# A change to a kernel

A Trainium2 kernel in raw Bass for eight cores. Each change is traced through the code before it is run; then its result is given, and at the end why.

## The inputs

From the reference program:

~~~python
D_MODEL = 1024
BATCH = 1
SEQ = 1024
DEPTH = 1
CHUNK = 64
N_MIXERS = 2
N_FOX = (DEPTH + N_MIXERS - 1) // N_MIXERS
N_S5 = DEPTH // N_MIXERS
FOX_HEADS = 16
FOX_HEAD_DIM = 64
FOX_WIDTH = FOX_HEADS * FOX_HEAD_DIM
Q_BLOCK = 128
FORGET_BIAS_INIT = 2.0
S5_WIDTH = D_MODEL
S5_GROUP = 16
S5_GROUPS = S5_WIDTH // S5_GROUP
S5_STATE = 64
DT_MIN = 1e-3
DT_MAX = 1e-1
PLE_DIM = 256
RMS_EPS = 1e-6
NEG_INF = -1e30
kernel_name = "fox_s5_interleaved_sandwich_ple"
~~~

The reference program's inputs, by name, type and shape, before any split over the cores:

~~~text
x: float32 [1, 1024, 1024]
p: float32 [1, 1, 1024, 256]
ln_pre: float32 [1, 1024]
ln_post: float32 [1, 1024]
fox_w_in: float32 [1, 1024, 4112]
fox_b_f: float32 [1, 16]
fox_w_out: float32 [1, 1024, 1024]
s5_w_in: float32 [0, 1024, 2048]
s5_lambda_re: float32 [0, 64, 64]
s5_lambda_im: float32 [0, 64, 64]
s5_log_dt: float32 [0, 64]
s5_b_re: float32 [0, 64, 64, 16]
s5_b_im: float32 [0, 64, 64, 16]
s5_c_re: float32 [0, 64, 16, 64]
s5_c_im: float32 [0, 64, 16, 64]
s5_d: float32 [0, 1024]
s5_w_glu: float32 [0, 1024, 1024]
s5_b_glu: float32 [0, 1024]
s5_w_out: float32 [0, 1024, 1024]
ple_w_proj: float32 [1, 256, 1024]
ple_w_gate: float32 [1, 1024, 1024]
ple_b_gate: float32 [1, 1024]
~~~

## The kernel

This version passes the check below. Parts that the changes do not touch are left out, as marked.

~~~python
from contextlib import ExitStack
import numpy as np
import concourse.bass as bass
from concourse import mybir
from concourse.alu_op_type import AluOpType as ALU
F32 = mybir.dt.float32
F32R = mybir.dt.float32r
ACT = mybir.ActivationFunctionType
CORES = 8
P = 128
D = 1024
T = 1024
KT = D // P
TT = T // P
HEADS = 16
HD = 64
PAIRS = HEADS // 2
OWN = P // CORES
PLE = 256
PK = PLE // P
EPS = 1e-6
NEG = -1e30
BIG = 3e38
HALF = 512
SCALE = HD ** -0.5
MMS = 3
S_HALF = (0, 0, 1)
M_HALF = (0, 1, 0)
CHUNK_HEADS = (5, 5, 6)
HEAD_AT = (0, 5, 10)
CHUNKS = len(CHUNK_HEADS)
CHUNK_W = [n * HD + (HEADS if c == 0 else 0) for c, n in enumerate(CHUNK_HEADS)]
FIRST_COLS, LATER_COLS = slice(0, CHUNK_W[0]), slice(CHUNK_W[0], 2 * CHUNK_W[0])
FIRST_PARTS = (slice(0, 2 * P), slice(2 * P, 4 * P), slice(4 * P, T))
WARM_UP = (13, 5)
FIRST_AT = tuple(part.start // P for part in FIRST_PARTS)
STAGES = 4
BLOCK = 32
ROW_AT = 2 * (TT + 1)
KK = KT // 2
EARLY_END = 2 * KK - 1
UNITS = ([("V", c, i) for c in range(CHUNKS) for i in range(KK)]
         + [(kind, h, i) for kind, h in (("Q", 0), ("Q", 1), ("Z", 0)) for i in range(KK)]
         + [("K", 0, 0)] + [("Z", 1, i) for i in range(KK)]
         + [("K", 1, 0), ("K", 2, 0), ("E", 1, 0), ("K", 3, 0), ("Y", 0, 0), ("K", 4, 0), ("Y", 0, 1), ("K", 5, 0),
            ("K", 6, 0), ("Y", 0, 2), ("K", 7, 0), ("Y", 1, 0), ("Y", 1, 1), ("Y", 1, 2), ("Y", 0, 3), ("Y", 1, 3), ("E", 0, 0)]
         + [("G", h, i) for h in range(2) for i in range(KK)])
UNIT = {u: n for n, u in enumerate(UNITS)}
FIRST_K = UNIT["K", 1, 0]
def unit_width(u):
    kind, c, _ = UNITS[u]
    return 2 * CHUNK_W[c] if kind == "V" else D
FIRST_Q = UNIT["Q", 0, 0]
SPLIT_AT = (["A", "B", "kt1", "pt", "vs"] * len(UNITS))[:FIRST_K]
SPLIT_AT += ["A", "B", "xqt", "A", "w01", "B", "vc0", "A", "B", "vc1", "A", "vc2", "B", "kt0", "A", "x0", "er"]
SPLIT_AT += [f"x{n}" for n in range(1, KT)] + ["w01"]
RAW_AT = [u % 3 if u < FIRST_Q else (0, 1, 2, "lp", "cb")[(u - FIRST_Q) % 5] if u < FIRST_K else 2 if u == FIRST_K
          else "in " + SPLIT_AT[u] for u in range(len(UNITS))]
def prior(places, u):
    before = [w for w in range(u) if places[w] == places[u]]
    return before[-1] if before else None
LO_DVE = [(kind == "V" and n < 2) or (u < FIRST_K and kind in "QZK" and u % 3 != 0)
          or (kind, n, i) in (("E", 0, 0), ("G", 1, 2), ("G", 1, 3)) for u, (kind, n, i) in enumerate(UNITS)]
def valid(kt):
    return P - OWN * kt
TURN_BANK = ((0, 1, 5), (2, 3, 4, 6, 7))
TURN_W = sum(valid(k) for k in TURN_BANK[0])
TURN_AT = {k: (b, sum(valid(j) for j in ks[:i])) for b, ks in enumerate(TURN_BANK) for i, k in enumerate(ks)}
SB, A_BANK, B_BANK = 0, 7, 3
TB = [4] * (HEADS - 1) + [2]
OB = [6] * (HEADS - 1) + [0]
OT = 6
Q_BANK, Z_BANK = (2, 4), (5, 6)
Y_BANK, E_BANK, G_BANK, X1_BANK = (7, 1), (2, 3), (0, 4, 7), (5, 6, 1, 5)
FINISH = (slice(0, HALF), slice(HALF, HALF + HALF // 2), slice(HALF + HALF // 2, D))
QUARTERS = 4
FILL = ([("K", p, h, k) for p in range(PAIRS) for h in range(2) for k in range(KT)]
        + [("Y", 0, h, k) for h in range(2) for k in range(KT - 2)])
LEAD = 4
def order():
    out, at = [], 0
    def fill(n):
        nonlocal at
        for f in FILL[at:at + n]:
            out.append(("fill", *f))
            if f[0] == "K" and f[3] == KT - 1:
                out.append(("k_drain", f[1], f[2]))
        at += n
    def split(*units):
        out.extend(("split", UNIT[u]) for u in units)
    def load(*units):
        out.extend(("load", UNIT[u]) for u in units)
    split(*(("Q", 1, i) for i in range(KK)))
# ... lines 94 to 99 left out
    fill(KT)
    split(("K", 1, 0))
    fill(KT)
    out += [("group", "Z", 1, k) for k in range(KT)] + [("z_gate", 1)]
    out += [("v_split", 0)]
    fill(LEAD)
    early = ([("E", 1, 0)], [("Y", 0, 0)], [("Y", 0, 1)], [], [("Y", 0, 2)], [],
             [("Y", 1, 0), ("Y", 1, 1), ("Y", 1, 2)])
    for pr in range(PAIRS - 1):
        h0, h1 = 2 * pr, 2 * pr + 1
        units = ([("K", pr + 2, 0)] if pr + 2 < PAIRS else []) + early[pr]
        load(*units)
        out += [("logits", pr), ("v_split", h1), ("reduce", pr, 0), ("exp", pr, 0)]
        if pr:
            out += [("o_sum", h0 - 1), ("gate", h0 - 1)]
        out += [("reduce", pr, 1), ("exp", pr, 1), ("bias", pr + 1)]
        fill(4)
        if pr:
            out += [("gate_turn", pr - 1), ("gate_split", pr - 1)]
        fill(1)
        out += [("turn", h0), ("turn_split", h0)]
        split(*units[:2])
        fill(3)
        out += [("weigh", h0), ("fold", h0), ("turn", h1), ("turn_split", h1)]
        out += [("v_split", h1 + 1), ("mask", pr + 1, 0), ("mask", pr + 1, 1)]
        fill(3)
        out += [("o_sum", h0), ("gate", h0)]
        fill(3)
        out += [("weigh", h1), ("fold", h1)]
        fill(2)
        split(*units[2:])
    pr, h0, h1 = PAIRS - 1, HEADS - 2, HEADS - 1
    load(("Y", 0, 3), ("Y", 1, 3), ("E", 0, 0))
    out += [("late_load", 0)]
    load(*(("G", 0, i) for i in range(KK - 1)))
    out += [("late_load", 1)]
    load(("G", 0, KK - 1))
    out += [("late_load", 2)]
    load(*(("G", 1, i) for i in range(KK)))
    out += [("logits", pr), ("v_split", h1)]
    split(("Y", 0, 3), ("Y", 1, 3))
    out += [("reduce", pr, 0), ("exp", pr, 0), ("o_sum", h0 - 1), ("gate", h0 - 1), ("reduce", pr, 1), ("exp", pr, 1)]
    fill(4)
    out += [("gate_turn", pr - 1), ("gate_split", pr - 1)]
    out += [("turn", h0), ("turn_split", h0), ("turn", h1), ("turn_split", h1)]
    fill(1)
    out += [("weigh", h0), ("fold", h0), ("weigh", h1), ("fold", h1)]
    out += [("hi", UNIT["E", 0, 0]), ("p_hi",)]
    split(("G", 0, 0), ("G", 0, 1))
    fill(1)
    out += [("o_sum", h0), ("gate", h0), ("o_sum", h1), ("gate", h1)]
    out += [("p_lo",), ("lo", UNIT["E", 0, 0]), ("root_table",)]
    fill(2)
    out += [("gate_turn", pr), ("gate_split", pr)]
    split(("G", 0, 2))
    out += [("bias_split",)]
    out += [("fill", "Y", 0, n, KT - 2) for n in range(2)] + [("fill", "Y", 0, n, KT - 1) for n in range(2)]
    out += [("post_norm",), ("hi", UNIT["G", 0, 3])] + [("fill", "E", 0, n, k) for k in range(PK) for n in range(2)]
    out += [("x1_sum", 0), ("x1_turn", 0), ("x1_sum", 1), ("x1_turn", 1), ("lo", UNIT["G", 0, 3])]
    out += [("gate_bias", n) for n in range(len(FINISH))]
    for q in range(QUARTERS):
        out += [("x1_split", q)]
        if q + 2 < QUARTERS:
            out += [("x1_sum", q + 2)]
        out += [("group", "G", 0, 2 * q + k) for k in range(2)]
        if q + 2 < QUARTERS:
            out += [("x1_turn", q + 2)]
        if q:
            split(("G", 1, q - 1))
    split(("G", 1, KK - 1))
    out += [("sigmoid_table",), ("finish", 0)]
    for part in (1, 2):
        out += [("group", "G", part, k) for k in range(KT)] + [("finish", part)]
    return out
ORDER = order()
def build(nc, x_t, x_n, xq, xq_t, p_t, mask, w_units, f_bias, g_pre, g_post, b_gate, scratch, rstd_row, out):
    with ExitStack() as ctx:
        def sb(name, shape, dt):
            return ctx.enter_context(nc.sbuf_tensor(name, shape, dt))
        def sem(name):
            return ctx.enter_context(nc.semaphore(name))
        vs = sb("vs", [P, 2, TT, 2, HD], F32R)
        qt = sb("qt", [P, 2, PAIRS, P], F32R)
        cb = sb("cb", [P, 2, T], F32)
        mask_sb = sb("mask_sb", [P, T], F32)
        pt = sb("pt", [P, 2, 2, 2 * TURN_W], F32R)
        sz = sb("sz", [P, D], F32)
        kw = sb("kw", [P, HALF], F32)
        ident = sb("ident", [P, P], F32)
        fold_ident = sb("fold_ident", [P, HD], F32)
        ones = sb("ones", [P, P], F32)
        ones_r = sb("ones_r", [1, P], F32R)
        fl = sb("fl", [P, TT, HEADS], F32)
        oz = sb("oz", [P, P], F32)
# ... lines 194 to 202 left out
        def shared(name, shape):
            with nc.sbuf_tensor(name, shape, F32) as first:
                pass
            return first, sb(name + "_split", shape, F32R)
        xh_raw, xh = shared("xh", [P, KT, T])
        xl_raw, xl = shared("xl", [P, KT, T])
        kt_raw, kt_ = shared("kt_", [P, 2, 2, T])
        xqt_raw, xqt = shared("xqt", [P, 2, KT, P])
        wsp_raw, wsp = shared("wsp", [P, 2, 2, D])
        v, v_w = shared("v", [P, TT, D])
        wraw, wraw_w = shared("wraw", [P, 3, D])
        lp, lp_w = shared("lp", [P, 2, T])
        rstd_b, rstd_w = shared("rstd_b", [P, T])
        ps = ctx.enter_context(nc.psum_tensor("ps", [P, 8, HALF], F32))
        def f32(ap):
            return ap.bitcast(F32)
        def half(n):
            return slice(n * HALF, (n + 1) * HALF)
        def halves(ap):
            return ap[:, 0], ap[:, 1]
        def v_cols(pr):
            return v_w[:, :, pr * P:(pr + 1) * P]
        split_place = {f"x{k}": halves((xh, xl)[k // 4][:, k % 4 * 2:k % 4 * 2 + 2]) for k in range(KT)}
        split_place |= {"xqt": halves(xqt[:].rearrange("p s k q -> p s (k q)")), "A": halves(wsp[:, 0]), "B": halves(wsp[:, 1]),
                        "kt0": halves(kt_[:, 0]), "kt1": halves(kt_[:, 1]),
                        "vs": halves(vs[:].rearrange("p a t h d -> p (a t h d)").rearrange("p (h n) -> p h n", h=2)),
                        "pt": halves(pt[:].rearrange("p a b n -> p (a b n)")[:, 0:2 * D].rearrange("p (h n) -> p h n", h=2))}
        split_place |= {f"vc{n}": (v_cols(2 * n), v_cols(2 * n + 1)) for n in range(3)}
        split_place |= {"w01": (wraw_w[:, 0], wraw_w[:, 1]), "er": (wraw_w[:, 2], rstd_w[:])}
        place_raw = {f"x{k}": (xh_raw, xl_raw)[k // 4][:, k % 4 * 2 + 1] for k in range(KT)}
        place_raw |= {"xqt": xqt_raw[:, 1].rearrange("p k q -> p (k q)"), "A": wsp_raw[:, 0, 1], "B": wsp_raw[:, 1, 1],
                      "kt0": kt_raw[:, 0, 1], "w01": wraw[:, 1], "er": rstd_b[:]}
        place_raw |= {f"vc{n}": v[:, :, (2 * n + 1) * P:(2 * n + 2) * P] for n in range(3)}
        raw_place = {0: wraw[:, 0], 1: wraw[:, 1], 2: wraw[:, 2], "lp": lp[:, 1], "cb": cb[:, 1]}
        def w_split(u, h):
            ap = split_place[SPLIT_AT[u]][h]
            return ap if len(ap.shape) == 3 else ap[:, 0:unit_width(u)]
        def w_cols(u, h, at, n):
            ap = split_place[SPLIT_AT[u]][h]
            return ap[:, at // P:(at + n) // P] if len(ap.shape) == 3 else ap[:, at:at + n]
        def w_raw(u):
            return raw_place[RAW_AT[u]][:, 0:unit_width(u)] if RAW_AT[u] in raw_place else place_raw[SPLIT_AT[u]]
        x_rows = (lp[:, 0], lp[:, 1], cb[:, 0], cb[:, 1])
        gate_work = (lp[0:HEADS, 0], lp[0:HEADS, 1], cb[0:HEADS, 0], cb[0:HEADS, 1])
        xq_raw, xq_first, q_nat = sz, rstd_b, lp[:, 0]
        p_raw, p_sp = kw[:, 0:PLE], kt_[:, 1, :, 0:PLE].rearrange("p s (k n) -> p s k n", k=PK)
        x1, yg, work = v[:, 2], v[:, 3], v[:, 4]
        xq_last, g_post_b, b_row = mask_sb, cb[:, 1], cb[0:1, 0]
        b_sp = (lp_w[0:1, 0], lp_w[0:1, 1])
        x_in = [sem(f"x_in{k}") for k in range(KT)]
        w_in = {r: sem(f"w_in_{r}".replace(" ", "_")) for r in dict.fromkeys(RAW_AT)}
        cb_in = [sem(f"cb_in{r}") for r in range(2)]
        (g_pre_in, bf_in, xq_in, xq_t_in, p_in, mask_in, gates_out, xq_last_in, g_post_in, b_in, out_done) = map(sem, (
            "g_pre_in", "bf_in", "xq_in", "xq_t_in", "p_in", "mask_in", "gates_out", "xq_last_in", "g_post_in", "b_in",
            "out_done"))
# ... lines 258 to 267 left out
        (q_ready, q_copied, q_turned, qt_hi, qt_lo, z_ready, z_sig, z_gated, p_hi, p_lo) = map(
            sem, ("q_ready", "q_copied", "q_turned", "qt_hi", "qt_lo", "z_ready",
                  "z_sig", "z_gated", "p_hi", "p_lo"))
        (k_ready, k_whole, k_hi, k_lo, cb_masked, logits_ready, logits_set, probs_set, turned, pt_hi, pt_lo) = map(sem, (
            "k_ready", "k_whole", "k_hi", "k_lo", "cb_masked", "logits_ready", "logits_set", "probs_set", "turned",
            "pt_hi", "pt_lo"))
        (vs_hi, vs_lo, pv_done, folded, rinv_set, o_summed, oz_set, oz_turned, oz_hi, oz_lo) = map(sem, (
            "vs_hi", "vs_lo", "pv_done", "folded", "rinv_set", "o_summed", "oz_set", "oz_turned", "oz_hi", "oz_lo"))
# ... lines 276 to 281 left out
        def lo_done(u):
            return (w_lo_dve if LO_DVE[u] else w_lo_pool), sum(LO_DVE[w] == LO_DVE[u] for w in range(u + 1))
        def loaded(u):
            return w_in[RAW_AT[u]], 16 * sum(RAW_AT[w] == RAW_AT[u] for w in range(u + 1))
        def used(u):
            kind, n, i = UNITS[u]
            if kind == "K":
                return k_ready, 2 * n + 2
            if kind == "E" and n == PK - 1:
                return ple_ready, 2
            if kind != "E" and i == KK - 1:
                return (v_ready, (n + 1) * TT) if kind == "V" else ({"Q": q_ready, "Z": z_ready, "Y": y_ready, "G": g_ready}[kind], n + 1)
            inner = [w for w in range(u + 1) if UNITS[w][0] == "E" and UNITS[w][1] < PK - 1
                     or UNITS[w][0] not in "KE" and UNITS[w][2] < KK - 1]
            return w_used, len(inner)
        @block.sync
        def _(sp):
            def place_free(u):
                kind, n, i = UNITS[u]
                if kind == "K":
                    sp.wait_ge(*used(prior(SPLIT_AT, u)))
                elif SPLIT_AT[u] == "xqt":
                    sp.wait_ge(z_ready, 2)
# ... lines 305 to 307 left out
                elif SPLIT_AT[u] == "w01":
                    sp.wait_ge(*used(UNIT["Y", 0, 0]))
                elif SPLIT_AT[u][:2] == "vc":
                    sp.wait_ge(vs_lo, 4 * int(SPLIT_AT[u][2]) + 4)
                elif SPLIT_AT[u] == "B":
                    sp.wait_ge(k_ready, 2 * PAIRS - 2)
                elif SPLIT_AT[u] == "kt0":
                    sp.wait_ge(logits_ready, HEADS - 2)
                elif SPLIT_AT[u] == "er":
                    sp.wait_ge(*lo_done(FIRST_K))
                    sp.wait_ge(k_whole, 2 * PAIRS)
                else:
                    sp.wait_ge(k_ready, 2 * PAIRS)
            def load_unit(u):
                before = prior(RAW_AT, u)
                if RAW_AT[u] not in raw_place:
                    place_free(u)
                elif before is not None:
                    sp.wait_ge(*lo_done(before))
                elif RAW_AT[u] in ("lp", "cb"):
                    sp.wait_ge(gate_dve, 6)
                raw, unit = w_raw(u), w_units[u, :, 0:unit_width(u)]
                if len(raw.shape) == 3:
                    unit = unit.rearrange("p (t n) -> p t n", t=TT)
                sp.dma_start(raw, unit).then_inc(w_in[RAW_AT[u]], 16)
            def load_bias(pr):
                for r in range(2):
                    if pr:
                        sp.wait_ge(logits_set, 2 * pr - 1 + r)
                    elif r == 1:
                        sp.wait_ge(*lo_done(max(u for u in range(FIRST_K) if RAW_AT[u] == "cb")))
                    sp.dma_start(cb[:, r], scratch[2 * pr + r:2 * pr + r + 1, :].to_broadcast([P, T])).then_inc(cb_in[r], 16)
            def load_rows(t):
                if t >= STAGES:
                    sp.wait_ge(squares, t - STAGES + 1)
                sp.dma_start(x_rows[t % STAGES], x_n[t]).then_inc(row_in[t % STAGES], 16)
# ... lines 344 to 380 left out
            for what, *a in ORDER:
# ... lines 382 to 385 left out
                if what == "late_load" and a[0] == 0:
                    sp.wait_ge(k_lo, 2 * PAIRS)
                    sp.dma_start(p_raw.rearrange("p (k n) -> p k n", k=PK), p_t).then_inc(p_in, 16)
                if what == "late_load" and a[0] == 1:
                    sp.wait_ge(cb_masked, HEADS)
                    sp.dma_start(xq_last[:], xq).then_inc(xq_last_in, 16)
                if what == "late_load" and a[0] == 2:
                    sp.wait_ge(logits_set, HEADS - 1)
                    sp.dma_start(b_row, b_gate).then_inc(b_in, 16)
                    sp.wait_ge(logits_set, HEADS)
                    sp.dma_start(g_post_b, g_post.to_broadcast([P, D])).then_inc(g_post_in, 16)
            for n, part in enumerate(FINISH):
                sp.wait_ge(g_add, n + 1)
                sp.dma_start(out[:, part], yg[:, part]).then_inc(out_done, 16)
            sp.wait_ge(out_done, 16 * len(FINISH))
        @block.gpsimd
        def _(pool):
            tt = nc.gpsimd.tensor_tensor
            def split_lo(u):
                if not LO_DVE[u]:
                    pool.wait_ge(w_hi, u + 1)
                    tt(w_split(u, 1), w_raw(u), f32(w_split(u, 0)), ALU.subtract).then_inc(w_lo_pool, 1)
            nc.gpsimd.memset(ident[:], 0.0).then_inc(zeros_set, 1)
            nc.gpsimd.memset(fold_ident[:], 0.0).then_inc(zeros_set, 1)
            nc.gpsimd.memset(ones[:], 1.0).then_inc(const_set, 1)
            pool.wait_ge(zeros_set, 2)
            nc.gpsimd.affine_select(out=ident[:], in_=ident[:], compare_op=ALU.not_equal, fill=1.0, base=0,
                                    pattern=[[-1, P]], channel_multiplier=1).then_inc(const_set, 1)
            for r in range(2):
                pool.wait_ge(const_set, r + 2)
                nc.gpsimd.affine_select(out=fold_ident[:], in_=fold_ident[:], compare_op=ALU.not_equal, fill=1.0,
                                        base=-HD * r, pattern=[[-1, HD]], channel_multiplier=1).then_inc(const_set, 1)
            for u in range(FIRST_Q + KK):
                split_lo(u)
            for what, *a in ORDER:
                if what in ("split", "lo"):
                    if a[0] == UNIT["G", 0, KK - 1]:
                        pool.wait_ge(x1_set, 2)
                    split_lo(a[0])
                elif what == "mask":
                    pr, r = a
                    if pr == 0 and r == 0:
                        pool.wait_ge(mask_in, 16)
                    pool.wait_ge(cb_in[r], 16 * (pr + 1))
                    tt(cb[:, r], cb[:, r], mask_sb[:], ALU.add).then_inc(cb_masked, 1)
                elif what == "v_split":
                    h = a[0]
                    pool.wait_ge(vs_hi, h + 1)
                    tt(vs[:, h % 2, :, 1, :], v[:, :, h * HD:(h + 1) * HD], f32(vs[:, h % 2, :, 0, :]),
                       ALU.subtract).then_inc(vs_lo, 1)
        @block.tensor
        def _(pe):
            mm = nc.tensor.matmul
            turn = nc.tensor.transpose
            def v_chunk(c, tiles):
                w = CHUNK_W[c]
                for k in range(KT):
# ... lines 443 to 445 left out
                    if c == 0 and k < 2:
                        pe.wait_ge(*(lo_done(0) if k else (w0_lo, 1)))
                    elif k % 2 == 0:
                        pe.wait_ge(*lo_done(u))
# ... lines 450 to 478 left out
            def group(kind, n, h, k):
# ... lines 480 to 492 left out
                if kind == "K" and first and h == 0 and n:
                    pe.wait_ge(k_whole, 2 * n - 1)
                if kind == "K" and first and h == 1 and n:
                    pe.wait_ge(logits_set, 2 * n)
                if kind == "Y" and first:
                    if h == 0:
                        pe.wait_ge(k_whole, 2 * PAIRS - 1)
                    else:
                        pe.wait_ge(logits_set, HEADS - 1)
                if kind == "Y":
                    pe.wait_ge(oz_lo, k + 1)
                if kind == "E" and first:
                    pe.wait_ge(p_lo, 1)
                    pe.wait_ge(pt_lo, HEADS)
                if kind == "G":
                    pe.wait_ge(x1_lo, k // 2 + 1)
                for e in range(MMS):
                    s, m = S_HALF[e], M_HALF[e]
                    if kind == "K":
                        lhs, rhs = w_split(u, s)[:, k * P:(k + 1) * P], (xh, xl)[m][:, k, half(h)]
                    elif kind == "E":
                        lhs, rhs = p_sp[:, s, k], w_split(u, m)[:, half(h)]
                    else:
                        part = FINISH[h] if kind == "G" else slice(0, HALF)
                        n_cols = part.stop - part.start
                        lhs, rhs = (qt if kind == "Y" else xqt)[:, s, k], w_cols(u, m, k % 2 * HALF + part.start % HALF, n_cols)
                    to = ps[:, bank, 0:n_cols if kind in "QZYG" else HALF]
                    if len(rhs.shape) == 3:
# ... lines 521 to 527 left out
            for what, *a in ORDER:
# ... lines 529 to 567 left out
                elif what == "weigh":
                    h = a[0]
                    pe.wait_ge(pt_lo, h + 1)
                    pe.wait_ge(vs_lo, h + 1)
                    if h == HEADS - 1:
                        pe.wait_ge(logits_set, HEADS)
# ... lines 574 to 591 left out
                    pe.wait_ge(oz_set, 2 * pr + 2)
                    turn(ps[:, OT, 3 * P:4 * P], oz[:], ident[:]).then_inc(oz_turned, 1)
                elif what == "gate_bias":
                    n = a[0]
                    pe.wait_ge(b_lo, 1)
                    pe.wait_ge(*((oz_set, HEADS), (pt_lo, HEADS - 1), (y_scaled, 1))[n])
                    part = FINISH[n]
                    for h in range(2):
                        mm(ps[:, G_BANK[n], 0:part.stop - part.start], ones_r[:], b_sp[h][:, part], start=(h == 0), stop=False)
                elif what == "x1_turn":
                    n = a[0]
                    pe.wait_ge(x1_set, n + 1)
                    pe.wait_ge(*((oz_lo, PAIRS), (oz_lo, PAIRS), (y_scaled, 2), (x1_lo, 1))[n])
                    for i in range(2):
                        m = turn(ps[:, X1_BANK[n], i * P:(i + 1) * P], x1[:, (2 * n + i) * P:(2 * n + i + 1) * P], ident[:])
                    m.then_inc(x1_turned, 1)
        @block.scalar
        def _(act):
            A = nc.scalar.activation
            def split_hi(u):
                act.wait_ge(*loaded(u))
                if u <= FIRST_K and prior(SPLIT_AT, u) is not None:
                    act.wait_ge(*used(prior(SPLIT_AT, u)))
                A(w_split(u, 0), w_raw(u), ACT.Copy).then_inc(w_hi, 1)
            def load_table(func):
                A(idle[:], ones[:, 0:1], func)
# ... lines 618 to 626 left out
            act.wait_ge(*loaded(0))
            A(w_split(0, 0)[:, LATER_COLS], w_raw(0)[:, LATER_COLS], ACT.Copy).then_inc(w_hi, 1)
            for k in range(1, KT):
                act.wait_ge(x_in[k], 16)
# ... lines 631 to 633 left out
            def square_rows(t):
                act.wait_ge(row_in[t % STAGES], 16 * (t // STAGES + 1))
                A(x_rows[t % STAGES], x_rows[t % STAGES], ACT.Square, accum_out=col[:, 0, t:t + 1]).then_inc(squares, 1)
# ... lines 637 to 640 left out
            for c in range(CHUNKS):
# ... lines 642 to 653 left out
                if c == 0:
# ... lines 655 to 660 left out
                    act.wait_ge(xq_scaled, 1)
                    A(xqt[:, 0].rearrange("p k n -> p (k n)"), xq_raw[:], ACT.Copy).then_inc(xqt_hi, 1)
                    act.wait_ge(col_dve, 1)
                    A(col[:, 3], col[:, 1], ACT.Sqrt).then_inc(col_act, 1)
# ... lines 665 to 671 left out
            for what, *a in ORDER:
                if what in ("split", "hi"):
                    split_hi(a[0])
                elif what == "q_drain":
# ... lines 676 to 678 left out
                    act.wait_ge(q_ready, n + 1)
                    A(q_nat[:, half(n)], ps[:, Q_BANK[n]], ACT.Copy, scale=col[:, 2, TT:TT + 1]).then_inc(q_copied, 1)
                elif what == "q_split":
                    for n in range(2):
                        act.wait_ge(q_turned, n + 1)
                        A(qt[:, 0, 4 * n:4 * n + 4].rearrange("p i q -> p (i q)"), ps[:, n], ACT.Copy).then_inc(qt_hi, 1)
                elif what == "z_gate":
                    n = a[0]
                    act.wait_ge(z_ready, n + 1)
                    A(sz[:, half(n)], ps[:, Z_BANK[n]], ACT.Sigmoid, scale=col[:, 2, TT:TT + 1]).then_inc(z_sig, 1)
                elif what == "p_hi":
                    act.wait_ge(p_in, 16)
                    act.wait_ge(logits_ready, HEADS)
                    A(p_sp[:, 0].rearrange("p k n -> p (k n)"), p_raw, ACT.Copy).then_inc(p_hi, 1)
                elif what == "bias_split":
                    act.wait_ge(b_in, 16)
                    act.wait_ge(turned, HEADS)
                    A(ones_r[:], ones[0:1], ACT.Copy).then_inc(b_hi, 1)
                    A(b_sp[0], b_row, ACT.Copy).then_inc(b_hi, 1)
                elif what == "k_drain":
                    pr, n = a
                    act.wait_ge(k_whole, 2 * pr + n + 1)
                    A(kt_[:, pr % 2, 0, half(n)], kw[:], ACT.Copy).then_inc(k_hi, 1)
                elif what == "v_split":
                    h = a[0]
# ... lines 704 to 710 left out
                elif what == "exp":
                    pr, r = a
                    h = 2 * pr + r
                    act.wait_ge(logits_set, h + 1)
                    A(lp[:, r], lp[:, r], ACT.Exp, scale=-1.0, bias=nmax[:, h:h + 1], accum_out=rsum[:, h:h + 1]).then_inc(probs_set, 1)
                elif what in ("root_table", "sigmoid_table"):
                    load_table(ACT.Sqrt if what == "root_table" else ACT.Sigmoid)
# ... lines 718 to 727 left out
                elif what == "post_norm":
                    for n in range(2):
                        act.wait_ge(y_ready, n + 1)
                        A(work[:, half(n)], ps[:, Y_BANK[n]], ACT.Square, scale=D ** -0.5, accum_out=ycol[:, n:n + 1]).then_inc(y_squared, 1)
                    act.wait_ge(ycol_dve, 1)
                    A(ycol[:, 3:4], ycol[:, 2:3], ACT.Sqrt).then_inc(ycol_act, 1)
                elif what == "x1_split":
                    n = a[0]
                    act.wait_ge(x1_turned, n + 1)
                    A(xqt[:, 0, 2 * n:2 * n + 2].rearrange("p k q -> p (k q)"), ps[:, X1_BANK[n], 0:2 * P], ACT.Copy).then_inc(x1_hi, 1)
                elif what == "finish":
                    n = a[0]
# ... lines 740 to 743 left out
        def _(dve):
            tt, ts, stt = nc.vector.tensor_tensor, nc.vector.tensor_scalar, nc.vector.scalar_tensor_tensor
            def split_lo(u):
                if LO_DVE[u]:
                    dve.wait_ge(w_hi, u + 1)
                    tt(w_split(u, 1), w_raw(u), f32(w_split(u, 0)), ALU.subtract).then_inc(w_lo_dve, 1)
            def refine(mean, work_, factor, result, done, count, act_done):
                dve.wait_ge(act_done, 1)
                nc.vector.reciprocal(factor, work_).then_inc(done, 1)
                dve.wait_ge(done, count + 1)
                tt(work_, factor, factor, ALU.mult).then_inc(done, 1)
                dve.wait_ge(done, count + 2)
                tt(work_, work_, mean, ALU.mult).then_inc(done, 1)
                dve.wait_ge(done, count + 3)
                ts(work_, work_, -0.5, 1.5, ALU.mult, ALU.add).then_inc(done, 1)
                dve.wait_ge(done, count + 4)
                tt(result, factor, work_, ALU.mult).then_inc(done, 1)
                dve.wait_ge(done, count + 5)
            def x_rest(k, tokens, done):
                stt(out=xl[:, k, tokens], in0=v[:, k, tokens], scalar=g_pre_sb[:, k:k + 1], in1=f32(xh[:, k, tokens]),
                    op0=ALU.mult, op1=ALU.subtract).then_inc(done, 1)
            def first_lo(cols, hi, lo):
                dve.wait_ge(hi, 1)
                tt(w_split(0, 1)[:, cols], w_raw(0)[:, cols], f32(w_split(0, 0)[:, cols]), ALU.subtract).then_inc(lo, 1)
            dve.wait_ge(w0_in, 16)
            nc.vector.tensor_copy(w_split(0, 0)[:, FIRST_COLS], w_raw(0)[:, FIRST_COLS]).then_inc(w0_hi, 1)
            first_lo(FIRST_COLS, w0_hi, w0_lo)
            dve.wait_ge(g_pre_in, 16)
# ... lines 772 to 782 left out
            for c in range(CHUNKS):
# ... lines 784 to 786 left out
                if c == 1:
# ... lines 788 to 790 left out
                    v0 = v[:, :, 0:CHUNK_HEADS[0] * HD]
                    tt(fl[:], fl[:], rstd[:, :, None].to_broadcast([P, TT, HEADS]), ALU.mult).then_inc(v_scaled, 1)
                    tt(v0, v0, rstd[:, :, None].to_broadcast([P, TT, CHUNK_HEADS[0] * HD]), ALU.mult).then_inc(v_scaled, 1)
                for t in range(1, TT, 2):
                    dve.wait_ge(v_ready, c * TT + t + 1)
                    scale = col[:, 2, t:t + 1] if c else 1.0
                    if c == 0:
                        ts(fl[:, t, :], ps[:, t, w:w + HEADS], 1.0, None, ALU.mult)
                    ts(v[:, t, at:at + w], ps[:, t, 0:w], scale, None, ALU.mult).then_inc(v_used_dve, 1)
                if c == 0:
                    for u in range(EARLY_END, 2 * KK):
                        split_lo(u)
                    dve.wait_ge(xq_t_in, 16)
                    xq3 = xq_raw[:].rearrange("p (k n) -> p k n", k=KT)
                    tt(xq3, xq3, g_pre_sb[:, :, None].to_broadcast([P, KT, P]), ALU.mult).then_inc(xq_scaled, 1)
                    dve.wait_ge(xqt_hi, 1)
                    tt(xqt[:, 1].rearrange("p k n -> p (k n)"), xq_raw[:], f32(xqt[:, 0].rearrange("p k n -> p (k n)")),
                       ALU.subtract).then_inc(xqt_lo, 1)
                    dve.wait_ge(squares, TT)
                    dve.wait_ge(xq_squared, 1)
                    ts(col[:, 1], col[:, 0], 1.0 / D, EPS, ALU.mult, ALU.add).then_inc(col_dve, 1)
                    refine(col[:, 1], col[:, 3], col[:, 2], col[:, 2], col_dve, 1, col_act)
                    nc.vector.transpose(kw[:, 0:BLOCK], col[:].rearrange("p a b -> p (a b)")[:, 0:BLOCK]).then_inc(row_turned, 1)
                if c == 1:
# ... lines 815 to 818 left out
                    dve.wait_ge(gate_dve, 1)
                    stt(out=w2, in0=w1, scalar=-1.0, in1=w1, op0=ALU.mult, op1=ALU.min).then_inc(gate_dve, 1)
                    dve.wait_ge(gate_act, 2)
                    stt(out=w2, in0=w1, scalar=0.0, in1=w3, op0=ALU.min, op1=ALU.subtract).then_inc(gate_dve, 1)
                    nc.vector.memset(w0, 1.0).then_inc(gate_dve, 1)
                    dve.wait_ge(gate_dve, 4)
                    nc.vector.tensor_tensor_scan(w1, w0, w2, 0.0, ALU.mult, ALU.add).then_inc(gate_dve, 1)
                    dve.wait_ge(gate_dve, 5)
                    ts(w0, w1, -1.0 / SCALE, None, ALU.mult).then_inc(gate_dve, 1)
            for what, *a in ORDER:
                if what in ("split", "lo"):
# ... lines 830 to 836 left out
                elif what == "z_gate":
                    n = a[0]
                    dve.wait_ge(z_sig, n + 1)
                    stt(out=sz[:, half(n)], in0=ps[:, Z_BANK[n]], scalar=col[:, 2, TT:TT + 1], in1=sz[:, half(n)],
                        op0=ALU.mult, op1=ALU.mult).then_inc(z_gated, 1)
                elif what == "bias_split":
                    dve.wait_ge(b_hi, 2)
                    tt(b_sp[1], b_row, f32(b_sp[0]), ALU.subtract).then_inc(b_lo, 1)
                elif what == "p_lo":
                    dve.wait_ge(p_hi, 1)
                    tt(p_sp[:, 1].rearrange("p k n -> p (k n)"), p_raw,
                       f32(p_sp[:, 0].rearrange("p k n -> p (k n)")), ALU.subtract).then_inc(p_lo, 1)
                elif what == "k_drain":
                    pr, n = a
# ... lines 851 to 854 left out
                    else:
                        dve.wait_ge(k_lo, i)
                    tt(kw[:], ps[:, (A_BANK, B_BANK)[n]], rstd_b[:, half(n)], ALU.mult).then_inc(k_whole, 1)
                    dve.wait_ge(k_hi, i + 1)
                    tt(kt_[:, pr % 2, 1, half(n)], kw[:], f32(kt_[:, pr % 2, 0, half(n)]), ALU.subtract).then_inc(k_lo, 1)
                elif what == "reduce":
                    pr, r = a
# ... lines 862 to 884 left out
                elif what == "gate":
# ... lines 886 to 892 left out
                    stt(out=oz[:, h % 2 * HD:(h % 2 + 1) * HD], in0=ps[:, OB[h], at:at + HD], scalar=rinv[:, h:h + 1],
                        in1=sz[:, h * HD:(h + 1) * HD], op0=ALU.mult, op1=ALU.mult).then_inc(oz_set, 1)
                elif what == "gate_split":
                    pr = a[0]
                    dve.wait_ge(oz_hi, pr + 1)
                    tt(qt[:, 1, pr], ps[:, OT, 3 * P:4 * P], f32(qt[:, 0, pr]), ALU.subtract).then_inc(oz_lo, 1)
                elif what == "post_norm":
                    dve.wait_ge(g_post_in, 16)
                    dve.wait_ge(y_squared, 1)
                    stt(out=yg[:, half(0)], in0=ps[:, Y_BANK[0]], scalar=-0.5, in1=g_post_b[:, half(0)],
                        op0=ALU.mult, op1=ALU.mult).then_inc(y_scaled, 1)
                    mean, root, inv, work_, factor = (ycol[:, i:i + 1] for i in range(2, 7))
                    dve.wait_ge(y_squared, 2)
                    ts(mean, ycol[:, 0:1], ycol[:, 1:2], EPS, ALU.add, ALU.add).then_inc(ycol_dve, 1)
                    stt(out=yg[:, half(1)], in0=ps[:, Y_BANK[1]], scalar=-0.5, in1=g_post_b[:, half(1)],
                        op0=ALU.mult, op1=ALU.mult).then_inc(y_scaled, 1)
                    dve.wait_ge(ycol_act, 1)
                    nc.vector.reciprocal(inv, root).then_inc(ycol_dve, 1)
                    dve.wait_ge(ycol_dve, 2)
                    stt(out=work_, in0=inv, scalar=mean, in1=inv, op0=ALU.mult, op1=ALU.mult).then_inc(ycol_dve, 1)
                    dve.wait_ge(ycol_dve, 3)
                    stt(out=factor, in0=work_, scalar=-3.0, in1=inv, op0=ALU.add, op1=ALU.mult).then_inc(ycol_dve, 1)
                    dve.wait_ge(ycol_dve, 4)
                elif what == "x1_sum":
                    n = a[0]
                    if n == 0:
                        dve.wait_ge(xq_last_in, 16)
                    dve.wait_ge(y_scaled, n // 2 + 1)
                    part = slice(n * 2 * P, (n + 1) * 2 * P)
                    stt(out=x1[:, part], in0=yg[:, part], scalar=ycol[:, 6:7], in1=xq_last[:, part],
                        op0=ALU.mult, op1=ALU.add).then_inc(x1_set, 1)
                elif what == "x1_split":
                    n = a[0]
                    dve.wait_ge(x1_hi, n + 1)
                    rows = slice(2 * n, 2 * n + 2)
                    tt(xqt[:, 1, rows].rearrange("p k q -> p (k q)"), ps[:, X1_BANK[n], 0:2 * P],
                       f32(xqt[:, 0, rows].rearrange("p k q -> p (k q)")), ALU.subtract).then_inc(x1_lo, 1)
                elif what == "finish":
                    n = a[0]
# ... lines 932 to 934 left out
                    dve.wait_ge(g_sig, n + 1)
                    tt(yg[:, part], ps[:, E_BANK[min(n, 1)], cols], work[:, part], ALU.mult).then_inc(g_mul, 1)
                    dve.wait_ge(g_mul, n + 1)
                    tt(yg[:, part], yg[:, part], x1[:, part], ALU.add).then_inc(g_add, 1)
def own_tokens(core):
    p = np.arange(P)
    return (TT - 1 - p // OWN) * P + OWN * core + p % OWN
def lay_out_units(w_in, w_out, w_gate, w_ple):
    wq, wk, wv, wz, wf = np.split(w_in, [D, 2 * D, 3 * D, 4 * D], axis=1)
    units = np.zeros((len(UNITS), P, D), np.float32)
    halves = {"Q": wq, "Z": wz, "Y": w_out, "G": w_gate}
    for u, (kind, n, i) in enumerate(UNITS):
# ... lines 947 to 961 left out
def kernel(**inputs):
# ... lines 963 to 966 left out
    shared = {
        "x_t": np.ascontiguousarray(x.T).reshape(KT, P, T),
        "x_n": np.ascontiguousarray(x).reshape(TT, P, D),
        "w_units": lay_out_units(a["fox_w_in"][0], a["fox_w_out"][0], a["ple_w_gate"][0], a["ple_w_proj"][0]),
        "f_bias": np.ascontiguousarray(a["fox_b_f"][0].reshape(HEADS, 1)),
        "g_pre": np.ascontiguousarray(a["ln_pre"][0].reshape(KT, P).T),
# ... lines 973 to 976 left out
    for core in range(CORES):
# ... lines 978 to 986 left out
    aps = {n: nc.dram_tensor(n, v.shape, F32, kind="ExternalInput").ap() for n, v in cores[0].items()}
    scratch = nc.dram_tensor("scratch", (HEADS, T), F32, kind="Internal").ap()
    rstd_row = nc.dram_tensor("rstd_row", (TT, P), F32, kind="Internal").ap()
    out = nc.dram_tensor("out", (P, D), F32, kind="ExternalOutput").ap()
# ... lines 991 to 993 left out
    for core in range(CORES):
# ... lines 995 to 997 left out
~~~

## The check

Each version is built for the chip and then run in the instruction-level simulator with its race detector on. The run must end, and the outputs must be finite and agree with the reference within bounds. A version can fail by a data race, a semaphore race, a deadlock, NaN or inf, wrong values, a read of memory that it has not written, or a refusal by the build. The simulator fills memory that was never written with NaN and refuses most reads of bytes that still belong to an earlier tile.

## Change 1, to the kernel above

~~~diff
--- before.py
+++ after.py
@@ -43,7 +43,7 @@
          + [(kind, h, i) for kind, h in (("Q", 0), ("Q", 1), ("Z", 0)) for i in range(KK)]
          + [("K", 0, 0)] + [("Z", 1, i) for i in range(KK)]
          + [("K", 1, 0), ("K", 2, 0), ("E", 1, 0), ("K", 3, 0), ("Y", 0, 0), ("K", 4, 0), ("Y", 0, 1), ("K", 5, 0),
-            ("K", 6, 0), ("Y", 0, 2), ("K", 7, 0), ("Y", 1, 0), ("Y", 1, 1), ("Y", 1, 2), ("Y", 0, 3), ("Y", 1, 3), ("E", 0, 0)]
+            ("K", 6, 0), ("Y", 0, 2), ("K", 7, 0), ("Y", 1, 0), ("Y", 1, 1), ("Y", 1, 2), ("E", 0, 0), ("Y", 0, 3), ("Y", 1, 3)]
          + [("G", h, i) for h in range(2) for i in range(KK)])
 UNIT = {u: n for n, u in enumerate(UNITS)}
 FIRST_K = UNIT["K", 1, 0]
@@ -52,7 +52,7 @@
     return 2 * CHUNK_W[c] if kind == "V" else D
 FIRST_Q = UNIT["Q", 0, 0]
 SPLIT_AT = (["A", "B", "kt1", "pt", "vs"] * len(UNITS))[:FIRST_K]
-SPLIT_AT += ["A", "B", "xqt", "A", "w01", "B", "vc0", "A", "B", "vc1", "A", "vc2", "B", "kt0", "A", "x0", "er"]
+SPLIT_AT += ["A", "B", "xqt", "A", "w01", "B", "vc0", "A", "B", "vc1", "A", "vc2", "B", "kt0", "wv", "A", "x0"]
 SPLIT_AT += [f"x{n}" for n in range(1, KT)] + ["w01"]
 RAW_AT = [u % 3 if u < FIRST_Q else (0, 1, 2, "lp", "cb")[(u - FIRST_Q) % 5] if u < FIRST_K else 2 if u == FIRST_K
           else "in " + SPLIT_AT[u] for u in range(len(UNITS))]
@@ -60,7 +60,7 @@
     before = [w for w in range(u) if places[w] == places[u]]
     return before[-1] if before else None
 LO_DVE = [(kind == "V" and n < 2) or (u < FIRST_K and kind in "QZK" and u % 3 != 0)
-          or (kind, n, i) in (("E", 0, 0), ("G", 1, 2), ("G", 1, 3)) for u, (kind, n, i) in enumerate(UNITS)]
+          or (kind, n, i) in (("G", 0, 3), ("G", 1, 2), ("G", 1, 3)) for u, (kind, n, i) in enumerate(UNITS)]
 def valid(kt):
     return P - OWN * kt
 TURN_BANK = ((0, 1, 5), (2, 3, 4, 6, 7))
@@ -103,22 +103,26 @@
     out += [("group", "Z", 1, k) for k in range(KT)] + [("z_gate", 1)]
     out += [("v_split", 0)]
     fill(LEAD)
-    early = ([("E", 1, 0)], [("Y", 0, 0)], [("Y", 0, 1)], [], [("Y", 0, 2)], [],
-             [("Y", 1, 0), ("Y", 1, 1), ("Y", 1, 2)])
+    early = ([("E", 1, 0)], [("Y", 0, 0)], [("Y", 0, 1)], [], [("Y", 0, 2)], [("Y", 1, 0)],
+             [("Y", 1, 1), ("Y", 1, 2), ("E", 0, 0)])
     for pr in range(PAIRS - 1):
         h0, h1 = 2 * pr, 2 * pr + 1
-        units = ([("K", pr + 2, 0)] if pr + 2 < PAIRS else []) + early[pr]
-        load(*units)
+        last = pr == PAIRS - 2
+        keys = [] if last else [("K", pr + 2, 0)]
+        load(*keys, *(early[pr] if last else []))
         out += [("logits", pr), ("v_split", h1), ("reduce", pr, 0), ("exp", pr, 0)]
         if pr:
             out += [("o_sum", h0 - 1), ("gate", h0 - 1)]
         out += [("reduce", pr, 1), ("exp", pr, 1), ("bias", pr + 1)]
+        load(*([] if last else early[pr]))
         fill(4)
         if pr:
             out += [("gate_turn", pr - 1), ("gate_split", pr - 1)]
         fill(1)
+        if last:
+            split(early[pr][0])
         out += [("turn", h0), ("turn_split", h0)]
-        split(*units[:2])
+        split(*keys, *(early[pr][1:] if last else early[pr]))
         fill(3)
         out += [("weigh", h0), ("fold", h0), ("turn", h1), ("turn_split", h1)]
         out += [("v_split", h1 + 1), ("mask", pr + 1, 0), ("mask", pr + 1, 1)]
@@ -127,9 +131,8 @@
         fill(3)
         out += [("weigh", h1), ("fold", h1)]
         fill(2)
-        split(*units[2:])
     pr, h0, h1 = PAIRS - 1, HEADS - 2, HEADS - 1
-    load(("Y", 0, 3), ("Y", 1, 3), ("E", 0, 0))
+    load(("Y", 0, 3), ("Y", 1, 3))
     out += [("late_load", 0)]
     load(*(("G", 0, i) for i in range(KK - 1)))
     out += [("late_load", 1)]
@@ -144,29 +147,21 @@
     out += [("turn", h0), ("turn_split", h0), ("turn", h1), ("turn_split", h1)]
     fill(1)
     out += [("weigh", h0), ("fold", h0), ("weigh", h1), ("fold", h1)]
-    out += [("hi", UNIT["E", 0, 0]), ("p_hi",)]
+    out += [("p_hi",)]
     split(("G", 0, 0), ("G", 0, 1))
     fill(1)
     out += [("o_sum", h0), ("gate", h0), ("o_sum", h1), ("gate", h1)]
-    out += [("p_lo",), ("lo", UNIT["E", 0, 0]), ("root_table",)]
     fill(2)
-    out += [("gate_turn", pr), ("gate_split", pr)]
-    split(("G", 0, 2))
-    out += [("bias_split",)]
+    out += [("gate_turn", pr), ("gate_split", pr), ("root_table",), ("p_lo",), ("bias_split",)]
     out += [("fill", "Y", 0, n, KT - 2) for n in range(2)] + [("fill", "Y", 0, n, KT - 1) for n in range(2)]
-    out += [("post_norm",), ("hi", UNIT["G", 0, 3])] + [("fill", "E", 0, n, k) for k in range(PK) for n in range(2)]
-    out += [("x1_sum", 0), ("x1_turn", 0), ("x1_sum", 1), ("x1_turn", 1), ("lo", UNIT["G", 0, 3])]
-    out += [("gate_bias", n) for n in range(len(FINISH))]
-    for q in range(QUARTERS):
-        out += [("x1_split", q)]
-        if q + 2 < QUARTERS:
-            out += [("x1_sum", q + 2)]
-        out += [("group", "G", 0, 2 * q + k) for k in range(2)]
-        if q + 2 < QUARTERS:
-            out += [("x1_turn", q + 2)]
-        if q:
-            split(("G", 1, q - 1))
-    split(("G", 1, KK - 1))
+    out += [("gate_bias", 0), ("gate_bias", 1), ("post_norm",), ("hi", UNIT["G", 0, 2])]
+    out += [("fill", "E", 0, n, k) for k in range(PK) for n in range(2)] + [("gate_bias", 2)]
+    out += [("x1_sum", 0), ("x1_turn", 0), ("x1_sum", 1), ("x1_turn", 1)]
+    out += [("x1_split", 0), ("x1_sum", 2), ("group", "G", 0, 0), ("x1_turn", 2), ("x1_split", 1), ("x1_sum", 3), ("group", "G", 0, 1)]
+    out += [("lo", UNIT["G", 0, 2]), ("hi", UNIT["G", 0, 3]), ("x1_split", 2), ("x1_turn", 3), ("group", "G", 0, 2), ("group", "G", 0, 3)]
+    out += [("lo", UNIT["G", 0, 3]), ("x1_split", 3)]
+    out += [("group", "G", 0, k) for k in range(4, KT)]
+    split(*(("G", 1, i) for i in range(KK)))
     out += [("sigmoid_table",), ("finish", 0)]
     for part in (1, 2):
         out += [("group", "G", part, k) for k in range(KT)] + [("finish", part)]
@@ -180,10 +175,10 @@
             return ctx.enter_context(nc.semaphore(name))
         vs = sb("vs", [P, 2, TT, 2, HD], F32R)
         qt = sb("qt", [P, 2, PAIRS, P], F32R)
-        cb = sb("cb", [P, 2, T], F32)
         mask_sb = sb("mask_sb", [P, T], F32)
         pt = sb("pt", [P, 2, 2, 2 * TURN_W], F32R)
         sz = sb("sz", [P, D], F32)
+        rstd_b = sb("rstd_b", [P, T], F32)
         kw = sb("kw", [P, HALF], F32)
         ident = sb("ident", [P, P], F32)
         fold_ident = sb("fold_ident", [P, HD], F32)
@@ -212,7 +207,7 @@
         v, v_w = shared("v", [P, TT, D])
         wraw, wraw_w = shared("wraw", [P, 3, D])
         lp, lp_w = shared("lp", [P, 2, T])
-        rstd_b, rstd_w = shared("rstd_b", [P, T])
+        cb, cb_w = shared("cb", [P, 2, T])
         ps = ctx.enter_context(nc.psum_tensor("ps", [P, 8, HALF], F32))
         def f32(ap):
             return ap.bitcast(F32)
@@ -228,10 +223,10 @@
                         "vs": halves(vs[:].rearrange("p a t h d -> p (a t h d)").rearrange("p (h n) -> p h n", h=2)),
                         "pt": halves(pt[:].rearrange("p a b n -> p (a b n)")[:, 0:2 * D].rearrange("p (h n) -> p h n", h=2))}
         split_place |= {f"vc{n}": (v_cols(2 * n), v_cols(2 * n + 1)) for n in range(3)}
-        split_place |= {"w01": (wraw_w[:, 0], wraw_w[:, 1]), "er": (wraw_w[:, 2], rstd_w[:])}
+        split_place |= {"w01": (wraw_w[:, 0], wraw_w[:, 1]), "wv": (wraw_w[:, 2].rearrange("p (t n) -> p t n", t=TT), v_cols(6))}
         place_raw = {f"x{k}": (xh_raw, xl_raw)[k // 4][:, k % 4 * 2 + 1] for k in range(KT)}
         place_raw |= {"xqt": xqt_raw[:, 1].rearrange("p k q -> p (k q)"), "A": wsp_raw[:, 0, 1], "B": wsp_raw[:, 1, 1],
-                      "kt0": kt_raw[:, 0, 1], "w01": wraw[:, 1], "er": rstd_b[:]}
+                      "kt0": kt_raw[:, 0, 1], "w01": wraw[:, 1], "wv": v[:, :, 6 * P:7 * P]}
         place_raw |= {f"vc{n}": v[:, :, (2 * n + 1) * P:(2 * n + 2) * P] for n in range(3)}
         raw_place = {0: wraw[:, 0], 1: wraw[:, 1], 2: wraw[:, 2], "lp": lp[:, 1], "cb": cb[:, 1]}
         def w_split(u, h):
@@ -246,9 +241,9 @@
         gate_work = (lp[0:HEADS, 0], lp[0:HEADS, 1], cb[0:HEADS, 0], cb[0:HEADS, 1])
         xq_raw, xq_first, q_nat = sz, rstd_b, lp[:, 0]
         p_raw, p_sp = kw[:, 0:PLE], kt_[:, 1, :, 0:PLE].rearrange("p s (k n) -> p s k n", k=PK)
-        x1, yg, work = v[:, 2], v[:, 3], v[:, 4]
+        x1, yg, work = rstd_b, sz, lp[:, 1]
         xq_last, g_post_b, b_row = mask_sb, cb[:, 1], cb[0:1, 0]
-        b_sp = (lp_w[0:1, 0], lp_w[0:1, 1])
+        b_sp = (lp_w[0:1, 0], cb_w[0:1, 0])
         x_in = [sem(f"x_in{k}") for k in range(KT)]
         w_in = {r: sem(f"w_in_{r}".replace(" ", "_")) for r in dict.fromkeys(RAW_AT)}
         cb_in = [sem(f"cb_in{r}") for r in range(2)]
@@ -313,9 +308,9 @@
                     sp.wait_ge(k_ready, 2 * PAIRS - 2)
                 elif SPLIT_AT[u] == "kt0":
                     sp.wait_ge(logits_ready, HEADS - 2)
-                elif SPLIT_AT[u] == "er":
+                elif SPLIT_AT[u] == "wv":
                     sp.wait_ge(*lo_done(FIRST_K))
-                    sp.wait_ge(k_whole, 2 * PAIRS)
+                    sp.wait_ge(vs_lo, HEADS - 2)
                 else:
                     sp.wait_ge(k_ready, 2 * PAIRS)
             def load_unit(u):
@@ -419,8 +414,8 @@
                 split_lo(u)
             for what, *a in ORDER:
                 if what in ("split", "lo"):
-                    if a[0] == UNIT["G", 0, KK - 1]:
-                        pool.wait_ge(x1_set, 2)
+                    if a[0] == UNIT["G", 0, 2]:
+                        pool.wait_ge(x1_set, QUARTERS)
                     split_lo(a[0])
                 elif what == "mask":
                     pr, r = a
@@ -511,7 +506,7 @@
                     if kind == "K":
                         lhs, rhs = w_split(u, s)[:, k * P:(k + 1) * P], (xh, xl)[m][:, k, half(h)]
                     elif kind == "E":
-                        lhs, rhs = p_sp[:, s, k], w_split(u, m)[:, half(h)]
+                        lhs, rhs = p_sp[:, s, k], w_cols(u, m, h * HALF, HALF)
                     else:
                         part = FINISH[h] if kind == "G" else slice(0, HALF)
                         n_cols = part.stop - part.start
@@ -595,6 +590,8 @@
                     n = a[0]
                     pe.wait_ge(b_lo, 1)
                     pe.wait_ge(*((oz_set, HEADS), (pt_lo, HEADS - 1), (y_scaled, 1))[n])
+                    if n == 2:
+                        pe.wait_ge(y_squared, 1)
                     part = FINISH[n]
                     for h in range(2):
                         mm(ps[:, G_BANK[n], 0:part.stop - part.start], ones_r[:], b_sp[h][:, part], start=(h == 0), stop=False)
@@ -602,6 +599,8 @@
                     n = a[0]
                     pe.wait_ge(x1_set, n + 1)
                     pe.wait_ge(*((oz_lo, PAIRS), (oz_lo, PAIRS), (y_scaled, 2), (x1_lo, 1))[n])
+                    if n == 2:
+                        pe.wait_ge(y_squared, 2)
                     for i in range(2):
                         m = turn(ps[:, X1_BANK[n], i * P:(i + 1) * P], x1[:, (2 * n + i) * P:(2 * n + i + 1) * P], ident[:])
                     m.then_inc(x1_turned, 1)
@@ -898,14 +897,15 @@
                     tt(qt[:, 1, pr], ps[:, OT, 3 * P:4 * P], f32(qt[:, 0, pr]), ALU.subtract).then_inc(oz_lo, 1)
                 elif what == "post_norm":
                     dve.wait_ge(g_post_in, 16)
-                    dve.wait_ge(y_squared, 1)
+                    dve.wait_ge(y_ready, 1)
                     stt(out=yg[:, half(0)], in0=ps[:, Y_BANK[0]], scalar=-0.5, in1=g_post_b[:, half(0)],
                         op0=ALU.mult, op1=ALU.mult).then_inc(y_scaled, 1)
                     mean, root, inv, work_, factor = (ycol[:, i:i + 1] for i in range(2, 7))
+                    dve.wait_ge(y_ready, 2)
+                    stt(out=yg[:, half(1)], in0=ps[:, Y_BANK[1]], scalar=-0.5, in1=g_post_b[:, half(1)],
+                        op0=ALU.mult, op1=ALU.mult).then_inc(y_scaled, 1)
                     dve.wait_ge(y_squared, 2)
                     ts(mean, ycol[:, 0:1], ycol[:, 1:2], EPS, ALU.add, ALU.add).then_inc(ycol_dve, 1)
-                    stt(out=yg[:, half(1)], in0=ps[:, Y_BANK[1]], scalar=-0.5, in1=g_post_b[:, half(1)],
-                        op0=ALU.mult, op1=ALU.mult).then_inc(y_scaled, 1)
                     dve.wait_ge(ycol_act, 1)
                     nc.vector.reciprocal(inv, root).then_inc(ycol_dve, 1)
                     dve.wait_ge(ycol_dve, 2)
~~~

### Trace

1. The diff, hunk by hunk.
- `UNITS`: ("E",0,0) moves ahead of ("Y",0,3).
- `SPLIT_AT`: "er" is dropped; "wv" is added for E00.
- `LO_DVE`: E00 moves to Pool; G03 moves to DVE.
- `order()`: early loads move behind `bias`; Y10 goes to pair 5; Y11, Y12 and E00 go to pair 6; the tail is rewritten.
- Tensors: `rstd_b` becomes plain, `cb` becomes shared with `cb_w`.
- Places: "wv" is `wraw_w[:, 2]` plus `v_cols(6)`.
- Aliases: `x1` is `rstd_b`, `yg` is `sz`, `work` is `lp[:, 1]`, `b_sp[1]` is `cb_w[0:1, 0]`.
- `place_free`: "wv" waits for `vs_lo` 14.
- Pool waits for `x1_set` 4 before the low half of G02.
- The E rhs goes through `w_cols`.
- PE gains `y_squared` waits in `gate_bias` 2 and `x1_turn` 2.
- DVE `post_norm`: two waits become `y_ready`, and the second `stt` moves up.

2. Do the counts still follow unit order? The places from K1 on are A, B, xqt, A, w01, B, vc0, A, B, vc1, A, vc2, B, kt0, wv, A, x0: 17 for 17 units. ACT splits K2, E10, K3, Y00, K4, Y01, K5, K6, Y02, K7, Y10, Y11, Y12, E00, Y03, Y13, G00, G01, then `hi` G02, `hi` G03, then G10 to G13. That is index order, so `w_hi >= u + 1` names the right unit. The DVE low halves run G03, G12, G13 and the Pool ones G00, G01, G02, G10, G11, both ascending. `used` is asked only for units before E00, so its `w_used` counts do not shift.

3. Can the SP waits deadlock? In pair 5, Y10 (vc2) needs `vs_lo` 12, met by `v_split` 11 earlier in that pair. In pair 6, Y11 (B) needs `k_ready` 14, or 112 fills; the printed lines give at least 20 + 6*16 = 116 by the end of pair 5. Y12 needs `logits_ready` 14, from the logits of pair 6. E00 needs `vs_lo` 14, from `v_split` 13, which stands in Pool's queue behind the masks that use the bias loaded in pair 5. None depends on the `bias` 7 that SP issues afterwards. Y03 and Y13 need `k_ready` 16, or 128 fills, against 132. No cycle appears.

4. Are the bytes at wv free? The raw DMA writes `v[:, :, 6 * P:7 * P]`, heads 12 and 13. `vs_lo` 14 means Pool has read heads 0 to 13, and each Pool read waited for ACT's `vs_hi`. ACT writes `wraw_w[:, 2]` only after the load, which waited for `lo_done(FIRST_K)`. The raw, high and low shapes are all [128, 8, 128]. The subtract is in place element by element, on SBUF operands that Pool may use. `w_cols(u, m, h * HALF, HALF)` yields four blocks of 128 columns. The output reshape under `if len(rhs.shape) == 3` is left out.

5. Do the new aliases clobber live data? `x1` overwrites `rstd_b`, whose last printed reads are DVE's k_drains; after each of them DVE waits for `k_hi`, which ACT raises only after its wait for `k_whole`. `yg` overwrites `sz`, last read by DVE's `gate` of head 15. `work` overwrites `lp[:, 1]`; ACT has already waited for `turned` HEADS in `bias_split`. `b_sp[1]` shares bytes with `b_row`: ACT's copy of it is finished at `b_hi` 2, then DVE subtracts in place, and PE waits for `b_lo`. `b_sp[0]` is in `lp[:, 0]`, apart from `work`. The F32R view of `cb` is written by DVE before PE reads it. The two swapped tensors have equal size, so space does not grow.

6. Does the new tail hang? DVE runs x1_sum 0, 1, x1_split 0, x1_sum 2, x1_split 1, x1_sum 3, x1_split 2, lo G03, x1_split 3. PE runs x1_turn 0, 1, G k=0, x1_turn 2, G k=1, x1_turn 3, G k=2, 3, then k=4. G k=2 needs `x1_lo` 2. G k=4 needs the low half of G02, held for `x1_set` 4, which x1_sum 3 supplies without needing that group. ACT's x1_split 2 needs `x1_turned` 3, issued after k=0. Every wait has an earlier supplier.

7. Are the PE writes to banks safe? `gate_bias` 0 takes bank 0 after `oz_set` 16, and `gate_bias` 1 takes bank 4 after `pt_lo` 15, both as before. `gate_bias` 2 takes bank 7, which is `Y_BANK[0]`: it waits for `y_scaled` 1 and now `y_squared` 1, covering both readers. `x1_turn` 2 takes bank 1 after `y_scaled` 2 and `y_squared` 2. The added waits close these.

8. Are the two readers of a Y bank still kept apart? ACT runs `act.wait_ge(y_ready, n + 1)`, then Square from `ps[:, Y_BANK[n]]`, then increments `y_squared`. DVE formerly ran `dve.wait_ge(y_squared, 1)` before reading bank 7, and `dve.wait_ge(y_squared, 2)` before bank 1. Now it runs `dve.wait_ge(y_ready, 1)` and reads bank 7, then `dve.wait_ge(y_ready, 2)` and reads bank 1. `y_squared` 2 is awaited only afterwards.

9. Does anything else order them? Before `post_norm` DVE waits for `g_post_in`, a DMA released by `logits_set` HEADS, long before; its `bias_split` needs ACT's `b_hi` 2, which precedes ACT's Square. Nothing in DVE's queue follows the Square. At `y_ready` 1 both engines can start streaming 512 columns of bank 7 over all 128 partitions. The same holds for bank 1 at `y_ready` 2. The Trainium skill's PSUM page says a ScalarE read and a VectorE read of one bank and quadrant collide, raise `PSUM_COLLISION` and mostly return wrong data. So this is an unordered bank access in the sense of that page, though both sides only read.

10. Do the `ycol` counts survive? `mean` still increments `ycol_dve` once after `y_squared` 2, and `reciprocal` still waits for `ycol_act`. Yes.

11. Weighing: places, counts, aliases and the tail close. What stays open is the pair of simultaneous reads of banks 7 and 1 by ACT and DVE, released by the same semaphore values. The forecast is a PSUM bank conflict reported as a data race in `post_norm`. The doubt is whether the detector counts read against read; if it does not, the printed lines give no other failure.

Verdict before the run: it fails with a data race (chance of passing: 42 in 100).

### Result

The version failed with a data race.

~~~text
PsumBankConflict: PSUM bank conflict (core 0): DVE READ(ps) and the earlier Activation READ(ps) both use PSUM bank 7, partitions 0-31, and nothing orders them: the earlier instruction is Activation instruction #175 and engine DVE is only synchronized with Activation instructions through #174.
Prior Instruction I-2837 : ACT Activation wait:S[y_ready]>=1 out=[dt.float32@lp_set+1024:[[2048, 128], [1, 512]], dt.float32@ycol_set:[[7, 128], [1, 1]]] in=[dt.float32@ps_set+3584:[[4096, 128], [1, 512]], 0, 0.03125, 0] func=ActivationFunctionType.Square  update:S[y_squared]++1
Current Instruction I-3357 : DVE TensorScalarPtr wait:S[y_ready]>=1 out=[dt.float32@sz_set:[[1024, 128], [1, 512]]] in=[dt.float32@ps_set+3584:[[4096, 128], [1, 512]], -0.5, dt.float32@cb_set+1024:[[2048, 128], [1, 512]]] op0=AluOpType.mult reverse0=False op1=AluOpType.mult reverse1=False apply_transpose=False is_tensor_scalar_addr=False is_scalar_tensor_tensor=True is_tensor_tensor_scan=False negate_second_output=False  update:S[y_scaled]++1
~~~

## Trying a fix

Steps 8 and 9 found this fault. DVE I-3357 and Activation I-2837 both read PSUM bank 7 on `y_ready` 1; the message counts Activation instructions only through #174, so #175 is unordered. Bank 1 has the same slip at `y_ready` 2. Each DVE read needs the matching `y_squared` count.

~~~diff
--- before.py
+++ after.py
@@ -898,9 +898,9 @@
                 elif what == "post_norm":
                     dve.wait_ge(g_post_in, 16)
-                    dve.wait_ge(y_ready, 1)
+                    dve.wait_ge(y_squared, 1)
                     stt(out=yg[:, half(0)], in0=ps[:, Y_BANK[0]], scalar=-0.5, in1=g_post_b[:, half(0)],
                         op0=ALU.mult, op1=ALU.mult).then_inc(y_scaled, 1)
                     mean, root, inv, work_, factor = (ycol[:, i:i + 1] for i in range(2, 7))
-                    dve.wait_ge(y_ready, 2)
+                    dve.wait_ge(y_squared, 2)
                     stt(out=yg[:, half(1)], in0=ps[:, Y_BANK[1]], scalar=-0.5, in1=g_post_b[:, half(1)],
                         op0=ALU.mult, op1=ALU.mult).then_inc(y_scaled, 1)
~~~

Each Square finishes before DVE reads its bank, so banks 7 and 1 have one reader at a time. ACT's Squares need only `y_ready`, which PE supplies before it waits for `y_scaled`, so no cycle arises. No increment changes; the later wait for `y_squared` 2 becomes redundant. The new aliases, the moved second `stt` and the rewritten tail stay. The remaining risk is a fault in the tail or the left-out lines that this message hid. Chance of passing: 86 in 100.

The patched version passed the check.

The message shows that the two reads of bank 7 need an order, and the pass shows that the `y_squared` wait gives it. The bank 1 edit was not run alone, so its need is not proven by a run. The patched version was not run on a chip. It cures the fault, giving up the overlap of each Square with DVE's read of the same bank. Another place would be ACT: each Square could wait for `y_scaled` instead. PE's added `y_squared` waits now follow from its `y_scaled` waits.

## Why change 1 failed

Two engines must not read one PSUM bank and quadrant without an order between them. The rule comes from the Trainium skill's PSUM page, and the check applies it to two reads too. Before the change, DVE's waits for `y_squared` stood ahead of both reads.

On a chip the results would be harmed if the streams overlap: that page measured `PSUM_COLLISION`, with mostly wrong data. This kernel on a chip: not run.

The trace in hindsight. The forecast was right. Steps 8 and 9 decided it. The result settles the doubt of step 11: the detector does count read against read.

Step 5 is false in "The two swapped tensors have equal size": `cb` is [P, 2, T], 8192 bytes per partition, and `rstd_b` is [P, T], 4096. Each keeps its own size, so the total still does not grow. Step 1 is false in "two waits become `y_ready`": only the `y_squared` 1 wait is replaced, the `y_ready` 2 wait is added, and the `y_squared` 2 wait stays, as step 8 says. Its "early loads move behind `bias`" is false for pair 6, where `load(*keys, *(early[pr] if last else []))` keeps them ahead of the logits, as step 3 assumes. Step 4 left the output reshape open because its lines are left out. The bank 1 pair of step 8 is not named by the message; the patched version orders it.

To carry over. When a wait on one reader's completion is replaced by a wait on the producer, check whether ScalarE and VectorE now read the same PSUM bank and quadrant unordered, since even two reads collide there.
